# A change to a kernel

A Trainium2 kernel in Tile. Each change is traced through the code before it is run; then its result is given, and at the end why.

## The inputs

From the reference program:

~~~python
D_MODEL = 1024
BATCH = 1
SEQ = 256
DEPTH = 1
DEC_BATCH = 1
DEC_SEQ = 2048
PAST_LEN = 128
GLA_HEADS = 4
GLA_WIDTH = D_MODEL // 2
GLA_DV = GLA_WIDTH // GLA_HEADS
GLA_DK = GLA_DV // 2
GLA_KWIDTH = GLA_HEADS * GLA_DK
GLA_GATE_RANK = 16
GLA_GATE_TAU = 16.0
GLA_CHUNK = 64
SGU_HEADS = 4
SGU_WIDTH = D_MODEL // 4
SGU_HEAD_DIM = SGU_WIDTH // SGU_HEADS
SGU_CHUNK = 128
POOL_WINDOWS = (2, 4, 8, 16)
POOL_GROUPS = len(POOL_WINDOWS)
POOL_WIDTH = D_MODEL // 4
POOL_GROUP_DIM = POOL_WIDTH // POOL_GROUPS
MIX_WIDTH = GLA_WIDTH + SGU_WIDTH + POOL_WIDTH
D_FF = ((8 * D_MODEL // 3 + 127) // 128) * 128
EPS = 1e-6
IN_PARTS = (GLA_KWIDTH, GLA_KWIDTH, GLA_WIDTH, GLA_WIDTH, 2 * GLA_GATE_RANK,
            SGU_WIDTH, SGU_WIDTH, POOL_WIDTH)
IN_WIDTH = sum(IN_PARTS)
IN_SPLITS = tuple(int(s) for s in np.cumsum(IN_PARTS)[:-1])
kernel_name = "hybrid_gla_sgu_pool_encoder"
_first_inputs = setup_inputs
_narrow_inputs = setup_inputs
~~~

The reference program's inputs, by name, type and shape:

~~~text
x_prompt: float32 [1, 256, 1024]
x_sample: float32 [1, 2048, 1024]
norm1_g: float32 [1, 1024]
w_in: float32 [1, 1024, 2336]
gla_gate_w2: float32 [1, 2, 16, 256]
gla_gate_b: float32 [1, 2, 256]
gla_norm_g: float32 [1, 512]
sgu_ln_g: float32 [1, 256]
sgu_ln_b: float32 [1, 256]
sgu_w: float32 [1, 4, 128, 128]
sgu_b: float32 [1, 4, 128]
pool_w: float32 [1, 4, 64, 64]
pool_scale: float32 [1, 256]
w_o: float32 [1, 1024, 1024]
norm2_g: float32 [1, 1024]
w_ffn_in: float32 [1, 1024, 5632]
conv_w: float32 [1, 3, 2816]
conv_b: float32 [1, 2816]
w_ffn_out: float32 [1, 2816, 1024]
norm_f: float32 [1024]
~~~

## The kernel

This version passes the check below. Parts that the changes do not touch are left out, as marked.

~~~python
import heapq
from contextlib import ExitStack
import numpy as np
import concourse.bass as bass
import concourse.tile as tile
from concourse import mybir
from concourse._compat import with_exitstack
F32 = mybir.dt.float32
F32R = mybir.dt.float32r
U8 = mybir.dt.uint8
AF = mybir.ActivationFunctionType
ALU = mybir.AluOpType
PSUM = bass.MemoryType.PSUM
DRAM = bass.MemoryType.DRAM
P = 128
D = 1024
KD = D // P
S_SAMPLE = 2048
S_PROMPT = 256
T = S_SAMPLE + S_PROMPT
NT = T // P
DFF = 2816
NJ = DFF // P
EPS = 1e-6
W1C = 1312
W2C = 1024
NRAW = 4
NAO = 10
NSR = 3
NT1 = 6
NRG = 3
NX = 4
AB = dict(acc=2, sq=1, hh=2, rb=1)
HG = 4
FG = (8, 3, 6, 16, 5, 2)
FF = (3, 2, 4, 3, 1, 0)
GD0 = (2, 2, 2, 5, 2, 2)
GF0 = (1, 1, 1, 2, 1, 1)
GD1 = (2, 2, 2, 2, 2, 2)
GF1 = (1, 1, 1, 2, 1, 1)
HP = (5, 3, 3, 3)
HL = (2, 2)
BM = (12, 9, 1, 6, 3)
MAN = ("DVE", "Activation", "Pool", "SP")
G1 = (0, 512, 896, 1312)
PARTS = (4, 3, 3, 4, 4, 4)
NU = max(PARTS)
CW = 292
C_ID = 0
C_TF = 128
C_TB = 256
C_MF = 384
C_MB = 512
C_CI = 640
C_IW = 642
C_EL = 644
C_ER = 660
C_N = 676
V_G1 = 0
V_SO = 8
V_G2 = 16
V_NF = 24
V_SB = 32
V_CW = 36
V_CB = V_CW + 3 * NJ
V_N = V_CB + NJ
CH = 288
BLOCKS = [
# ... lines 69 to 72 left out
SUPERS = [(12, 4), (8, 4), (16, 2), (4, 4), (0, 4)]
class Pipe:
    def __init__(self):
        self.pos, self.n, self.heap = 0, 0, []
    def add(self, gen, delay=0):
        self.n += 1
        heapq.heappush(self.heap, (self.pos + delay, self.n, gen))
    def step(self):
        at, n, gen = heapq.heappop(self.heap)
        try:
            d = next(gen)
        except StopIteration:
            return
        heapq.heappush(self.heap, (max(at, self.pos) + d, n, gen))
    def tick(self):
        self.pos += 1
        while self.heap and self.heap[0][0] <= self.pos:
            self.step()
    def flush(self):
        while self.heap:
            self.step()
@with_exitstack
def trunk(ctx: ExitStack, tc: tile.TileContext, xT, wa, wb, gw2, gb, rows, wsT, plw, wo, w1, w2, vec, cst, yT):
    nc = tc.nc
    V, SC, GP, TE, SY = nc.vector, nc.scalar, nc.gpsimd, nc.tensor, nc.sync
    const = ctx.enter_context(tc.tile_pool(name="const", bufs=1))
    rawp = ctx.enter_context(tc.tile_pool(name="rawp", bufs=NRAW, side="right"))
    psp = ctx.enter_context(tc.tile_pool(name="psp", bufs=1, space=PSUM))
    dr = ctx.enter_context(tc.tile_pool(name="dr", bufs=1, space=DRAM))
    ctx.enter_context(tc.manual_schedule(engines={mybir.EngineType.PE}))
    def ps(name):
        return psp.tile([P, 512], F32, tag="ps", name=name, bufs=5)
    def pmt(name):
        return psp.tile([P, 512], F32, tag="pm", name=name, bufs=3)
    def rawt(name):
        return rawp.tile([P, 1024], F32, tag="raw", name=name)
    d_q = [dr.tile([P, 512], F32, name=f"dq{i}") for i in range(NT)]
    d_o = [dr.tile([P, 512], F32, name=f"do{i}") for i in range(NT)]
    d_e = [dr.tile([P, 512], F32, name=f"de{i}") for i in range(NT)]
    d_c = [dr.tile([P, 2, 2, P], F32, name=f"dc{i}") for i in range(NT)]
    d_w = [dr.tile([P, KD, P], F32, name=f"dw{c}") for c in range(KD)]
    d_x = {s: dr.tile([P, KD, n * P], F32, name=f"dx{s}") for s, n in SUPERS}
    d_h = {s: dr.tile([P, KD, n * P], F32, name=f"dh{s}") for s, n in SUPERS[:2]}
    d_b = {(b, kk): dr.tile([P, 7, CW], F32, name=f"db{b}_{kk}") for b in range(1, len(BLOCKS)) for kk in range(4)}
    cs = const.tile([P, C_N], F32, name="cs")
    vc = const.tile([P, V_N], F32, name="vc")
    ident = cs[:, C_ID:C_ID + P]
    tri = const.tile([P, 2, P], F32R, name="tri")
    msk = const.tile([P, 2, P], U8, name="msk")
    ones = const.tile([P, P], F32, name="ones")
    V.memset(ones, 1.0)
    mhalf = const.tile([P, 8], F32, name="mhalf")
    V.memset(mhalf, -0.5)
    rr = const.tile([P, NT], F32, name="rr")
    rh = const.tile([P, NT], F32, name="rh")
    cc = const.tile([P, NT, 4], F32, name="cc")
    r2 = const.tile([P, NT], F32, name="r2")
    def split(hi, lo, src, scale=None, eng=None):
        if scale is None:
            SC.activation(hi, src, AF.Copy)
            (eng or V).tensor_tensor(out=lo, in0=src, in1=hi.bitcast(F32), op=ALU.subtract)
        else:
            SC.activation(hi, src, AF.Copy, scale=scale)
            V.scalar_tensor_tensor(out=lo, in0=src, scalar=scale, in1=hi.bitcast(F32),
                                   op0=ALU.mult, op1=ALU.subtract)
    def mm3(out, lh, ll, rhs_h, rhs_l, first, last):
        TE.matmul(out, lh, rhs_h, start=first, stop=False)
        TE.matmul(out, lh, rhs_l, start=False, stop=False)
        TE.matmul(out, ll, rhs_h, start=False, stop=last)
    h4 = lambda t_: t_.rearrange("p (h d) -> p h d", h=4)
    v4 = lambda t_: t_.rearrange("p (h e d) -> p h e d", h=4, e=2)
    pipe, hpipe, hjobs = Pipe(), Pipe(), []
    SC.preload_act_table_set("natural_log_exp_and_others")
    pre = {}
    def pool(name, bufs, side=None):
        return tc.alloc_tile_pool(name=name, bufs=bufs, side=side, reuse_waits="tile")
    xpool = pool("xpool", 2)
    if True:
# ... lines 151 to 154 left out
        wh = [wp.tile([P, 2, W1C], F32R, name=f"wk{k}") for k in range(KD)]
        XW = 16 + P
        PAD = 8
        xs, post = {}, {}
        def load1(i):
            xt = xpool.tile([P, KD, P], F32, tag="xt", name="xt")
            SY.dma_start(out=xt, in_=xT[i])
            xs[i] = [xt]
        def prep1(i):
            xt = xs[i][0]
            xh = xpool.tile([P, KD, P], F32R, tag="xh", name="xh")
            xl = xpool.tile([P, KD, P], F32R, tag="xl", name="xl")
            split(xh, xl, xt)
            sq = sp.tile([P, KD, P], F32, tag="sq", name="sq", bufs=1)
            SC.activation(sq, xt, AF.Square)
            GP.tensor_tensor(out=sq[:, 0:4], in0=sq[:, 0:4], in1=sq[:, 4:8], op=ALU.add)
            GP.tensor_tensor(out=sq[:, 0:2], in0=sq[:, 0:2], in1=sq[:, 2:4], op=ALU.add)
            GP.tensor_tensor(out=sq[:, 0], in0=sq[:, 0], in1=sq[:, 1], op=ALU.add)
            xs[i] = (xh, xl, sq)
        load1(0)
        SY.dma_start(out=vc, in_=vec)
        HW1 = W1C // 2
        for k in range(KD):
            for a in range(2):
                raw = rawt("rawa")
                SY.dma_start(out=raw[:, 0:HW1], in_=wa[k][:, a * HW1:(a + 1) * HW1])
                split(wh[k][:, 0, a * HW1:(a + 1) * HW1], wh[k][:, 1, a * HW1:(a + 1) * HW1], raw[:, 0:HW1],
                      vc[:, V_G1 + k:V_G1 + k + 1])
            if k == 0:
# ... lines 184 to 187 left out
        SY.dma_start(out=cs, in_=cst)
# ... lines 189 to 195 left out
        SY.dma_start(out=zr[96:98, 0:512], in_=gb)
        zw = sp.tile([98, 512], F32R, name="zw", bufs=1)
        SC.activation(zw, zr[:, 0:512], AF.Copy)
        V.tensor_tensor(out=zw[32:64], in0=zr[32:64, 0:512], in1=zw[32:64].bitcast(F32), op=ALU.subtract)
        zl = sp.tile([98, 512], F32R, tag="qd", name="zl", bufs=1)
        V.tensor_tensor(out=zl[96:98], in0=zr[96:98, 0:512], in1=zw[96:98].bitcast(F32), op=ALU.subtract)
        SY.dma_start(out=zw[97:98].bitcast(F32), in_=zl[97:98].bitcast(F32))
        pw = sp.tile([P, 2, P], F32, name="pw", bufs=1)
        SY.dma_start(out=pw, in_=plw)
        NZ = 2
        af = [sp.tile([P, 512], F32, name=f"af{i}", bufs=1) for i in range(NZ)]
        ab = [sp.tile([P, 512], F32, name=f"ab{i}", bufs=1) for i in range(NZ)]
        for t_ in af + ab:
            GP.memset(t_, 0.0)
        lrs = [sp.tile([98, P], F32R, name=f"lrs{i}", bufs=1) for i in range(NZ)]
        for t_ in lrs:
            GP.memset(t_[96:98].bitcast(F32), 1.0)
        def stat1(i):
            pss = ps("pss")
            TE.matmul(pss[:, 0:1], xs[i][2][:, 0], ones[:, 0:1], start=True, stop=True)
            ms = sp.tile([P, 1], F32, tag="ms", name="ms")
            V.tensor_scalar(out=ms, in0=pss[:, 0:1], scalar1=1.0 / D, scalar2=EPS, op0=ALU.mult, op1=ALU.add)
            GP.tensor_tensor(out=rr[:, i:i + 1], in0=ms, in1=mhalf[:, 0:1], op=ALU.pow)
            GP.tensor_scalar(out=rh[:, i:i + 1], in0=rr[:, i:i + 1], scalar1=0.5, scalar2=None, op0=ALU.mult)
        def evac1(i, p1, pm, g):
            c0, c1 = G1[g], G1[g + 1]
            SC.activation(p1[:, c0:c1], pm[g][:, 0:c1 - c0], AF.Copy, scale=rr[:, i:i + 1])
        def main1(tiles):
            p1 = {i: sp.tile([P, W1C], F32, tag="p1", name="p1", bufs=3) for i in tiles}
            pm = {i: [(ps if n else pmt)(f"pm{g}") for g in range(3)] for n, i in enumerate(tiles)}
            def mm(i, k, g):
                xh, xl, _ = xs[i]
                c0, c1 = G1[g], G1[g + 1]
                mm3(pm[i][g][:, 0:c1 - c0], xh[:, k], xl[:, k], wh[k][:, 0, c0:c1], wh[k][:, 1, c0:c1], k == 0, k == KD - 1)
                pipe.tick()
            if tiles[0] in (0, NT - 1):
                for k in range(KD):
# ... lines 233 to 238 left out
                for n, i in enumerate(tiles):
                    for g in (2, 0, 1):
                        evac1(i, p1[i], pm[i], g)
                    pipe.add(post1(i, p1[i]), 2 + 8 * n)
            else:
                i, = tiles
                for g in (2, 0, 1):
                    for k in range(KD):
                        mm(i, k, g)
                        if g == 2 and k == 2:
                            stat1(i)
                    evac1(i, p1[i], pm[i], g)
                    if g == 2:
                        pipe.add(post1(i, p1[i]), 10 if i == 2 else 3)
        state = {}
        def post1(i, p1):
# ... lines 255 to 259 left out
            lr3 = sp.tile([P, 3, 32], F32, tag="lr3", name="lr3", bufs=1)
# ... lines 261 to 268 left out
            xp = sp.tile([P, 2, 2 * PAD + P], F32, tag="xp", name="xp", bufs=3)
# ... lines 270 to 273 left out
            e1 = sp.tile([P, 512], F32, tag="e1", name="e1", bufs=1)
# ... lines 275 to 277 left out
            la = sp.tile([P, 512], F32, tag="la", name="la", bufs=1)
            V.scalar_tensor_tensor(out=la, in0=pz, scalar=0.0, in1=e1, op0=ALU.min, op1=ALU.subtract)
            lah = sp.tile([P, 512], F32R, tag="lah", name="lah", bufs=1)
            lal = sp.tile([P, 512], F32R, tag="lal", name="lal", bufs=1)
# ... lines 282 to 303 left out
            qd = sp.tile([P, 512], F32, tag="qd", name="qd", bufs=1)
            kd = sp.tile([P, 512], F32, tag="kd", name="kd", bufs=1)
            SC.activation(qd, pg, AF.Exp)
            SC.activation(kd, pg, AF.Exp, scale=-1.0)
            ee = sp.tile([P, 4, 2], F32, tag="ee", name="ee")
# ... lines 309 to 322 left out
            qT = sp.tile([P, 512], F32, tag="qT", name="qT")
            kT = sp.tile([P, 512], F32, tag="kT", name="kT", bufs=1)
# ... lines 325 to 331 left out
            if not last_of:
                nx = sp.tile([P, 512], F32, tag="sx", name="sx")
            if first_of:
                SC.activation(nx[0:64], pu[0:64], AF.Copy)
            else:
                sx = state["sx"]
                SC.activation(sx[64:128], pu[64:128], AF.Copy)
                V.tensor_tensor(out=h4(sx), in0=h4(sx), in1=cc[:, i - 1].rearrange("p (h e) -> p h e", e=1).to_broadcast([P, 4, P]),
                                op=ALU.mult)
# ... lines 341 to 346 left out
            for e, at in ((0, a0), (1, a1)):
                pa = ps(f"pa{e}")
                for h in range(4):
                    TE.matmul(pa[:, h * P:(h + 1) * P], kT[64 * e:64 * e + 64, h * P:(h + 1) * P],
                              qT[64 * e:64 * e + 64, h * P:(h + 1) * P], start=True, stop=True)
                V.copy_predicated(h4(at), msk[:, e:e + 1].to_broadcast([P, 4, P]), h4(pa))
            at = sp.tile([P, 512], F32, tag="at", name="at", bufs=1)
# ... lines 354 to 356 left out
            for h in range(4):
                TE.matmul(po[:, h * P:(h + 1) * P], at[:, h * P:(h + 1) * P], vv[:, h], start=True, stop=True)
            os_ = sp.tile([P, 512], F32, tag="os", name="os", bufs=1)
            SC.activation(os_, po, AF.Copy)
            GP.dma_start(out=d_o[i], in_=os_)
        def pool_tile(i, xp, first, last):
            W = 2 * PAD + P
            s2 = sp.tile([P, 2, W], F32, tag="s2", name="s2", bufs=1)
            s4 = sp.tile([P, 2, W], F32, tag="s4", name="s4", bufs=1)
            s8 = sp.tile([P, W], F32, tag="s8", name="s8", bufs=1)
            s16 = sp.tile([P, W], F32, tag="s16", name="s16", bufs=1)
# ... lines 368 to 371 left out
            dd = sp.tile([P, 2, P], F32, tag="dd", name="dd", bufs=1)
            for (r0, b, sw) in ((0, 0, s2[:, 0]), (64, 0, s4[:, 0]), (0, 1, s8), (64, 1, s16)):
# ... lines 374 to 380 left out
                V.scalar_tensor_tensor(out=dd[r, b], in0=sw[r, PAD:PAD + P], scalar=cs[r, C_IW + b:C_IW + b + 1],
                                       in1=xp[r, b, PAD:PAD + P], op0=ALU.mult, op1=ALU.subtract)
            co = sp.tile([P, 2, 2, P], F32R, tag="co", name="co", bufs=1)
            split(co[:, 0], co[:, 1], dd)
            GP.dma_start(out=d_c[i], in_=co.bitcast(F32))
        def wo_prep(c):
# ... lines 387 to 394 left out
            for b in range(2):
                TE.matmul(pf[:, b * P:(b + 1) * P], pw[:, b], rv[:, 6 + b], start=True, stop=True)
            SC.activation(raw[:, 6 * P:8 * P], pf[:, 0:2 * P], AF.Copy)
            GP.dma_start(out=d_w[c], in_=rv)
        for i in range(NT):
# ... lines 400 to 403 left out
            if 2 <= i < 2 + KD:
                pipe.add(wo_prep(i - 2), 1)
            if i >= 12 and len(pre) < NRAW:
                k = len(pre)
                pre[k] = rawt("rawb")
# ... lines 409 to 414 left out
    if True:
# ... lines 416 to 419 left out
        wh = [wp.tile([P, 2, W2C], F32R, name=f"vk{k}") for k in range(KD)]
        ws = wp.tile([P, 4, P], F32, name="ws")
        rw = wp.tile([P, 512], F32, name="rw")
        xs, ld = {}, {}
        ready = pipe.pos + 34
        def hold(d):
            return max(d, ready - pipe.pos)
        def load2(i):
            xt = xpool.tile([P, KD, P], F32, tag="xt", name="xt2")
            SY.dma_start(out=xt, in_=xT[i])
            first_of, last_of = i in (0, 16), i in (15, 17)
            sl = sp2.tile([P, 512], F32, tag="sl", name="sl", bufs=3)
            if last_of:
                GP.memset(sl[64:128], 0.0)
            else:
                SY.dma_start(out=sl[64:128], in_=d_e[i][64:128])
            if first_of:
                GP.memset(sl[0:64], 0.0)
            else:
                SY.dma_start(out=sl[0:64], in_=d_e[i - 1][0:64])
            qT = sp2.tile([P, 512], F32, tag="qT", name="qT2")
            SY.dma_start(out=qT, in_=d_q[i])
            oi = sp2.tile([P, 512], F32, tag="oi", name="oi")
            SY.dma_start(out=oi, in_=d_o[i])
            xh = xpool.tile([P, KD, P], F32R, tag="xh", name="xh2")
            xl = xpool.tile([P, KD, P], F32R, tag="xl", name="xl2")
            split(xh, xl, xt)
            if not last_of:
                pv_ = ld[i + 1][0]
                for h in range(4):
                    V.scalar_tensor_tensor(out=sl[64:128, h * P:(h + 1) * P], in0=pv_[64:128, h * P:(h + 1) * P],
                                           scalar=cc[64:128, i, h:h + 1], in1=sl[64:128, h * P:(h + 1) * P],
                                           op0=ALU.mult, op1=ALU.add)
            xs[i] = (xh, xl)
            ld[i] = (sl, qT, oi)
        def gla2(i, box):
            sl, qT, oi = ld[i]
            po = ps("po2")
            for h in range(4):
                TE.matmul(po[:, h * P:(h + 1) * P], qT[:, h * P:(h + 1) * P], sl[:, h * P:(h + 1) * P], start=True, stop=True)
            V.tensor_tensor(out=oi, in0=po, in1=oi, op=ALU.add)
            sq = sp2.tile([P, 512], F32, tag="sq", name="sq2", bufs=1)
            SC.activation(sq, oi, AF.Square)
            so = sp2.tile([P, 4], F32, tag="so", name="so")
            V.tensor_reduce(out=so, in_=h4(sq), axis=mybir.AxisListType.X, op=ALU.add)
            V.tensor_scalar(out=so, in0=so, scalar1=1.0 / P, scalar2=EPS, op0=ALU.mult, op1=ALU.add)
            GP.tensor_tensor(out=so, in0=so, in1=mhalf[:, 0:4], op=ALU.pow)
            V.tensor_scalar(out=so, in0=so, scalar1=rh[:, i:i + 1], scalar2=None, op0=ALU.mult)
            box["so"] = so
            return
            yield 0
        def sgu2(i, pm, get, t0):
            uv = sp2.tile([P, 512], F32, tag="uv", name="uv")
            SC.activation(uv, pm, AF.Gelu_apprx_tanh, scale=rr[:, i:i + 1])
            bs = sp2.tile([P, 8], F32, tag="bs", name="bs")
            V.bn_stats(out=bs[:, 0:6], in_=uv[:, 256:512])
            mv = sp2.tile([P, 2], F32, tag="mv", name="mv")
            V.bn_aggr(out=mv, in_=bs[:, 0:6])
            V.tensor_scalar(out=mv[:, 1:2], in0=mv[:, 1:2], scalar1=EPS, scalar2=None, op0=ALU.add)
            GP.tensor_tensor(out=mv[:, 1:2], in0=mv[:, 1:2], in1=mhalf[:, 0:1], op=ALU.pow)
            vn = sp2.tile([P, 256], F32, tag="vn", name="vn")
            V.tensor_scalar(out=vn, in0=uv[:, 256:512], scalar1=mv[:, 0:1], scalar2=mv[:, 1:2],
                            op0=ALU.subtract, op1=ALU.mult)
            V.tensor_tensor(out=vn, in0=vn, in1=rw[:, 0:256], op=ALU.mult)
            V.tensor_tensor(out=vn, in0=vn, in1=rw[:, 256:512], op=ALU.add)
            yield 8
            pb = ps("pb")
            for h in range(4):
                TE.matmul(pb[:, h * 64:(h + 1) * 64], ws[:, h], vn[:, h * 64:(h + 1) * 64], start=True, stop=True)
            for h in range(4):
                V.scalar_tensor_tensor(out=uv[:, h * 64:(h + 1) * 64], in0=pb[:, h * 64:(h + 1) * 64],
                                       scalar=vc[:, V_SB + h:V_SB + h + 1], in1=uv[:, h * 64:(h + 1) * 64],
                                       op0=ALU.add, op1=ALU.mult)
            yield hold(4)
            mh, ml = get()
            pt = ps("ptu")
            for b in range(2):
                TE.transpose(pt[:, b * P:(b + 1) * P], uv[:, b * P:(b + 1) * P], ident)
            split(mh[:, 4:6, t0:t0 + P], ml[:, 4:6, t0:t0 + P], pt[:, 0:256].rearrange("p (b t) -> p b t", t=P))
        def gate2(i, pm, box, get, t0):
            oi, so = ld[i][2], box["so"]
            th = sp2.tile([P, 512], F32, tag="th", name="th")
            SC.activation(th, pm, AF.Tanh, scale=rh[:, i:i + 1])
            V.scalar_tensor_tensor(out=th, in0=th, scalar=1.0, in1=pm, op0=ALU.add, op1=ALU.mult)
            for h in range(4):
                V.scalar_tensor_tensor(out=th[:, h * P:(h + 1) * P], in0=oi[:, h * P:(h + 1) * P],
                                       scalar=so[:, h:h + 1], in1=th[:, h * P:(h + 1) * P], op0=ALU.mult, op1=ALU.mult)
            yield hold(6)
            mh, ml = get()
            pt = ps("ptg")
            for b in range(4):
                TE.transpose(pt[:, b * P:(b + 1) * P], th[:, b * P:(b + 1) * P], ident)
            split(mh[:, 0:4, t0:t0 + P], ml[:, 0:4, t0:t0 + P], pt.rearrange("p (b t) -> p b t", t=P))
        def pool2(i, get, t0):
            mh, ml = get()
            SY.dma_start(out=mh[:, 6:8, t0:t0 + P].bitcast(F32), in_=d_c[i][:, 0])
            SY.dma_start(out=ml[:, 6:8, t0:t0 + P].bitcast(F32), in_=d_c[i][:, 1])
            return
            yield
        def main2(i, n, get, t0):
            pipe.add(pool2(i, get, t0), hold(6))
            xh, xl = xs[i]
            box = {}
            pipe.add(gla2(i, box), 2)
            pm = [pmt(f"qm{g}") for g in range(2)]
            def mm(k, g):
                mm3(pm[g], xh[:, k], xl[:, k], wh[k][:, 0, g * 512:(g + 1) * 512], wh[k][:, 1, g * 512:(g + 1) * 512],
                    k == 0, k == KD - 1)
                hpipe.tick()
                pipe.tick()
            if n == 0:
                for k in range(KD):
                    for g in (1, 0):
                        mm(k, g)
                pipe.add(sgu2(i, pm[1], get, t0))
            else:
                for k in range(KD):
                    mm(k, 1)
                pipe.add(sgu2(i, pm[1], get, t0))
                for k in range(KD):
                    mm(k, 0)
            pipe.add(gate2(i, pm[0], box, get, t0))
        def wo_load(c):
            raws = []
            for a in range(2):
                rv = box2["acc"].tile([P, 4, P], F32, tag="wr", name="wr", bufs=2)
                SY.dma_start(out=rv, in_=d_w[c][:, 4 * a:4 * a + 4])
                raws.append(rv)
            oh = box2["o"].tile([P, KD, P], F32R, tag="oh", name="oh")
            ol = box2["o"].tile([P, KD, P], F32R, tag="ol", name="ol")
            return raws, oh, ol
        def wo_split(w, a):
            raws, oh, ol = w
            split(oh[:, 4 * a:4 * a + 4], ol[:, 4 * a:4 * a + 4], raws[a])
        def xr_load(s, m, c):
            xr = box2["o"].tile([P, 4, P], F32, tag="xr", name="xr")
            SY.dma_start(out=xr[:, 0:m], in_=xT[s:s + m, :, c].rearrange("i p t -> p i t"))
            return xr
        def stat2(s, m, acc, alloc):
            pn = ps("pn2")
            for q in range(m):
                o = q % 2 * P
                TE.matmul(pn[:, q:q + 1], acc[q // 2][:, o:o + P], ones[:, 0:1], start=True, stop=True)
            V.tensor_scalar(out=r2[:, s:s + m], in0=pn[:, 0:m], scalar1=1.0 / D, scalar2=EPS, op0=ALU.mult, op1=ALU.add)
            GP.tensor_tensor(out=r2[:, s:s + m], in0=r2[:, s:s + m], in1=mhalf[:, 0:m], op=ALU.pow)
            if s in d_h:
                hjobs.append((s, m))
                if len(hjobs) == 1:
                    hpipe.add(hmake(alloc))
            return
            yield
        def hmake(alloc):
            while hjobs:
                s, m = hjobs[0]
                for o in range(0, m * P, 256):
                    rb = alloc("rb")
                    for q in range(2):
                        i = s + o // P + q
                        SC.activation(rb[:, q * P:(q + 1) * P], ident, AF.Copy, scale=r2[:, i:i + 1])
                    yield 4
                    pr = ps("pr2")
                    TE.matmul(pr[:, 0:256], ones, rb[:, 0:256], start=True, stop=True)
                    SC.activation(rb[:, 0:256], pr[:, 0:256], AF.Copy)
                    h = {}
                    for c in range(KD + 1):
                        if c < KD:
                            h[c] = alloc("hh")[:, 0:256]
                            SY.dma_start(out=h[c], in_=d_x[s][:, c, o:o + 256])
                        if c:
                            V.scalar_tensor_tensor(out=h[c - 1], in0=h[c - 1], scalar=vc[:, V_G2 + c - 1:V_G2 + c],
# ... lines 590 to 592 left out
                        yield HG
                hjobs.pop(0)
        def store(dst, src):
            SY.dma_start(out=dst, in_=src)
            return
            yield
        def out2(s, m, get, between=None):
            mh, ml = get()
            n = m * P
            width = 256
            alloc = atmp if between else lambda name: box2["acc"].tile([P, 256], F32, tag=name, name=name, bufs=AB[name])
            acc = [alloc("acc") for _ in range(0, n, width)]
            nxt = wo_load(0), xr_load(s, m, 0)
            for a in range(2):
                wo_split(nxt[0], a)
            for c in range(KD):
                (_, oh, ol), xr = nxt
                if c + 1 < KD:
                    nxt = [wo_load(c + 1), None]
                pw_ = pmt("pw")
                for k in range(KD):
                    mm3(pw_[:, 0:n], oh[:, k], ol[:, k], mh[:, k, 0:n], ml[:, k, 0:n], k == 0, k == KD - 1)
                    if c + 1 < KD and k == 2:
                        nxt[1] = xr_load(s, m, c + 1)
                    if c + 1 < KD and k in (3, 5):
                        wo_split(nxt[0], k // 2 - 1)
                    (pipe if between else hpipe).tick()
                xf = xr.rearrange("p a t -> p (a t)")[:, 0:n]
                V.tensor_tensor(out=xf, in0=pw_[:, 0:n], in1=xf, op=ALU.add)
                if between and c + 1 < KD:
                    pipe.add(store(d_x[s][:, c], xf), 1)
                else:
                    (SY if between else GP).dma_start(out=d_x[s][:, c], in_=xf)
                for a, o in zip(acc, range(0, n, width)):
                    w = min(width, n - o)
                    if c == 0:
                        SC.activation(a[:, 0:w], xf[:, o:o + w], AF.Square)
                    else:
                        sq = alloc("sq")
                        SC.activation(sq[:, 0:w], xf[:, o:o + w], AF.Square)
                        (V if between else GP).tensor_tensor(out=a[:, 0:w], in0=a[:, 0:w], in1=sq[:, 0:w], op=ALU.add)
            pipe.add(stat2(s, m, acc, alloc), 12)
        box2 = {}
        def getter(s):
            def get():
                if "o" not in box2:
                    s1p.release()
                    box2["acc"] = pool("accp", 2, "right")
                    box2["o"] = pool("s2o", 2, "right")
                if s not in box2:
                    box2[s] = tuple(box2["o"].tile([P, KD, 512], F32R, tag=f"m{a}", name=f"m{a}", bufs=1) for a in "hl")
                return box2[s]
            return get
        seq = [(s, m, i) for s, m in SUPERS for i in reversed(range(s, s + m))]
        load2(seq[0][2])
        for k in range(KD):
            if k not in pre:
                pre[k] = rawt("rawb")
                SY.dma_start(out=pre[k], in_=wb[k])
            split(wh[k][:, 0], wh[k][:, 1], pre[k], vc[:, V_G1 + k:V_G1 + k + 1])
        SY.dma_start(out=ws, in_=wsT)
        SY.dma_start(out=rw, in_=rows.partition_broadcast(P))
        due = None
        for n, (s, m, i) in enumerate(seq):
            if i == s + m - 1:
                get = getter(s)
            if n + 1 < len(seq):
                load2(seq[n + 1][2])
            main2(i, n, get, (i - s) * P)
            if due is not None:
                out2(*due)
                due = None
            if i == s:
                due = (s, m, get)
        pipe.flush()
        s2p.release()
        w2p.release()
        xpool.release()
    with tc.manual_schedule(engines={getattr(mybir.EngineType, n) for n in MAN}):
        fb = pool("fb", 1)
        ft = pool("ft", 1)
        fa = pool("fa", 1)
        def tmp(name):
            return fu.tile([P, CW], F32, tag="t", name=name, bufs=NT1)
        def xtmp(name):
            return ft.tile([P, 2, CW], F32, tag="x", name=name, bufs=NX)
        def atmp(name):
            if name in ("acc", "rb"):
                return ft.tile([P, CW], F32, tag="ac", name=name, bufs=2)
            return ft.tile([P, CW], F32, tag="sq", name=name, bufs=2)
        def begin(gen):
            pipe.add(gen, next(gen))
        def cols_of(segs):
            col, out = 0, []
            for (base, S, s0, n) in segs:
                out.append((col, base, S, s0 - 1, s0 + n + 1))
                col += n + 2
            return col, out
        def load_cols(dst, segs, ks, src):
            for (col, base, S, lo, hi) in cols_of(segs)[1]:
                if lo < 0:
                    zero(dst[:, :, col:col + 1])
                if hi > S:
                    zero(dst[:, :, col + hi - 1 - lo:col + hi - lo])
                for s, m in SUPERS:
                    a, e = max(lo, s * P - base, 0), min(hi, (s + m) * P - base, S)
                    if a < e:
                        o = base - s * P
                        SY.dma_start(out=dst[:, :, col + a - lo:col + e - lo], in_=src[s][:, ks, o + a:o + e])
        def zero(ap):
            GP.memset(ap, 0.0)
        def width_of(blk):
            return max(cols_of(segs)[0] for segs in blk)
        def load_pair(blk, q, kk, src):
            w, segs = width_of(blk), blk[q]
            t = xtmp("xs")
            n = cols_of(segs)[0]
            if n < w:
                zero(t[:, :, n:w])
            load_cols(t, segs, slice(kk, kk + 5, 4), src)
            return t[:, :, 0:w]
        BP = dict(B11=(0, 0), B21=(0, 1), T3=(1, 0), B22=(1, 1), T1=(2, 0), T2=(2, 1), T4=(3, 0))
        PAIRS = ((0, V), (2, V), (1, GP), (3, GP))
        def btiles():
            return [fb.tile([P, 2, 2 if p < 3 else 1, 4, CW], F32R, tag=f"B{p}", name=f"B{p}") for p in range(4)]
        def hprep(blk, box):
            w = box["w"] = width_of(blk)
            B = box["B"] = btiles()
            xs = {0: [load_pair(blk, q, 0, d_h) for q in range(2)]}
            yield 4
            xs[1] = [load_pair(blk, q, 1, d_h) for q in range(2)]
            yield box["wait"]
            def put(n, kk, src, eng=None):
                p, e = BP[n]
                split(B[p][:, 0, e, kk, 0:w], B[p][:, 1, e, kk, 0:w], src, eng=eng)
            for kk in range(4):
                if 1 <= kk < 3:
                    xs[kk + 1] = [load_pair(blk, q, kk + 1, d_h) for q in range(2)]
                h = {(a, q): xs[kk][q][:, a] for q in range(2) for a in range(2)}
                put("B11", kk, h[0, 0])
                V.tensor_tensor(out=h[0, 0], in0=h[0, 1], in1=h[0, 0], op=ALU.subtract)
                GP.tensor_tensor(out=h[0, 1], in0=h[1, 1], in1=h[0, 1], op=ALU.subtract)
                put("B22", kk, h[1, 1])
                GP.tensor_tensor(out=h[1, 1], in0=h[1, 1], in1=h[0, 0], op=ALU.subtract)
                put("B21", kk, h[1, 0])
                GP.tensor_tensor(out=h[1, 0], in0=h[1, 0], in1=h[1, 1], op=ALU.subtract)
                yield HP[0]
                put("T1", kk, h[0, 0])
# ... lines 741 to 746 left out
        def bmake(bi):
# ... lines 748 to 750 left out
            for segs in blk:
                dg = atmp("rb")
                n, cols = cols_of(segs)
                if n < w:
                    zero(dg[:, n:w])
                for (col, base, S, lo, hi) in cols:
                    if lo < 0:
                        zero(dg[:, col:col + 1])
                    if hi > S:
                        zero(dg[:, col + hi - 1 - lo:col + hi - lo])
                    t = max(lo, 0)
                    while t < min(hi, S):
                        i, r = divmod(base + t, P)
                        e = min(t + P - r, hi, S)
                        SC.activation(dg[:, col + t - lo:col + e - lo], ident[:, r:r + e - t], AF.Copy, scale=r2[:, i:i + 1])
                        t = e
                rb.append(dg[:, 0:w])
            yield BM[0]
            pr = [ps("pr3") for _ in range(2)]
            for q in range(2):
                TE.matmul(pr[q][:, 0:w], ones, rb[q], start=True, stop=True)
            for q in range(2):
                SC.activation(rb[q], pr[q][:, 0:w], AF.Copy)
            for kk in range(4):
                x = [load_pair(blk, q, kk, d_x) for q in range(2)]
                yield BM[1]
                for q in range(2):
# ... lines 778 to 793 left out
        def bload(bi, box):
            w = box["w"] = width_of(BLOCKS[bi])
            B = box["B"] = btiles()
            got = {}
            def load(kk, p):
                m = 2 if p < 3 else 1
                got[kk, p] = xtmp("b")[:, 0:m, 0:w]
                SY.dma_start(out=got[kk, p], in_=d_b[bi, kk][:, 2 * p:2 * p + m, 0:w])
            for p, _ in PAIRS:
                load(0, p)
            yield box["wait"]
            for kk in range(4):
                for p, eng in PAIRS:
# ... lines 807 to 816 left out
        def loadw1(i):
            j = i % NJ
            ra, ru = rawt("rawa").rearrange("p (k n) -> p k n", k=KD), rawt("rawu").rearrange("p (k n) -> p k n", k=KD)
            SY.dma_start(out=ra, in_=w1[j][:, 0])
            SY.dma_start(out=ru, in_=w1[j][:, 1])
            rw1[i] = ra, ru
        def comb(out, a, b, o):
            if out is None:
                out = fa.tile([P, 4, P], F32, tag="sr", name="sr", bufs=NSR)
            GP.tensor_tensor(out=out, in0=a, in1=b, op=o)
            return out
        def operands():
            total = len(BLOCKS) * NJ
            def s1_of(i):
                ru = rw1[i][1]
                return comb(None, ru[:, 0:4], ru[:, 4:8], ALU.add)
            s1 = s1_of(0)
            s2 = comb(None, s1, rw1[0][0][:, 0:4], ALU.subtract)
            for i in range(total):
                ra, ru = rw1.pop(i)
                A = fw[i] = {}
                def op(n, src, eng=None):
                    A[n] = fa.tile([P, 2, 4, P], F32R, tag="ao", name=n, bufs=NAO)
                    split(A[n][:, 0], A[n][:, 1], src, eng=eng)
# ... lines 841 to 863 left out
        def astep(n=1):
            for _ in range(n):
                next(ops, None)
        def lead(n, d):
            for _ in range(n):
                astep()
                yield d
        def ffn1(i, j, box, us):
# ... lines 872 to 888 left out
            def add(out, a, b):
                V.tensor_tensor(out=out, in0=a, in1=b, op=ALU.add)
            cw = lambda e: vc[:, V_CW + e * NJ + j:V_CW + e * NJ + j + 1]
            out = us[j] = {}
            def gate(q, a, up, d):
# ... lines 894 to 904 left out
                uh = fu.tile([P, CW - 2], F32R, tag="uh", name="uh", bufs=2 * NU + 2)
                ul = fu.tile([P, CW - 2], F32R, tag="ul", name="ul", bufs=2 * NU + 2)
# ... lines 907 to 930 left out
        def loadw2(job):
            j0, n, c, t = job
            gr[job] = fu.tile([P, NU, P], F32, tag="rg", name="rg", bufs=NRG)[:, 0:n]
            SY.dma_start(out=gr[job], in_=w2[c][:, j0:j0 + n])
        def prepw2(job):
            rv, n = gr.pop(job), job[1]
            gh = fu.tile([P, NU, P], F32R, tag="gh", name="gh", bufs=2)
            gl = fu.tile([P, NU, P], F32R, tag="gl", name="gl", bufs=2)
            gw[job] = gh, gl
            SC.activation(gh[:, 0:n], rv, AF.Copy)
            yield 2
            V.tensor_tensor(out=gl[:, 0:n], in0=rv, in1=gh[:, 0:n].bitcast(F32), op=ALU.subtract)
        def before(jobs):
            yield 1
            loadw2(jobs[0])
            loadw2(jobs[1])
            yield 12
            begin(prepw2(jobs[0]))
            yield 5
            begin(prepw2(jobs[1]))
            yield 2
            loadw2(jobs[2])
            loadw2(jobs[3])
        def sqadd(acc, src, no, g=None):
            if acc[1]:
                s = atmp("sq")[:, 0:no]
                SC.activation(s, src, AF.Square)
                yield 2
                (GP if g is None else V).tensor_tensor(out=acc[0], in0=acc[0], in1=s, op=ALU.add)
            else:
                SC.activation(acc[0], src, AF.Square)
                acc[1] = True
            if g is not None:
                SC.activation(src, src, AF.Copy, scale=g)
        def ffn2(jobs, t, sel, xs, us, no, accs=None, scaled=False):
            j0, n, c, _ = jobs[t]
            gh, gl = gw.pop(jobs[t])
# ... lines 968 to 985 left out
        def load2f(segs, q, w):
            x2 = fu.tile([P, KD, CW], F32, tag=f"x2{q}", name="x2")
            n = cols_of(segs)[0]
            if n < w:
                zero(x2[:, :, n:w])
            load_cols(x2, segs, slice(0, KD), d_x)
            return x2
        def finish(blk, q, xs, no, acc, gaps, nxt=None):
# ... lines 994 to 1001 left out
            r = ft.tile([P, 4], F32, tag="rt", name="rt", bufs=2)
# ... lines 1003 to 1025 left out
        def starts_of(no):
            return list(range(0, no - P + 1, P)) + [no - P]
        def last_norm(blk, q, xs, no, acc):
# ... lines 1029 to 1037 left out
            r = ft.tile([P, 4], F32, tag="rt", name="rt", bufs=2)
# ... lines 1039 to 1058 left out
        starts = [sum(PARTS[:q]) for q in range(len(PARTS))]
        box = {"wait": 8}
        loadw1(0)
        loadw1(1)
# ... lines 1063 to 1070 left out
        xs = {q: load2f(segs, q, box["w"]) for q, segs in enumerate(BLOCKS[0])}
# ... lines 1072 to 1106 left out
                    def nxt(q=q, nx=nx, segs=BLOCKS[bi + 1][q], w=nbox["w"]):
                        nx[q] = load2f(segs, q, w)
# ... lines 1109 to 1135 left out
def kernel(**inputs):
# ... lines 1137 to 1162 left out
    so = np.concatenate([g["gla_norm_g"][0], np.ones(256, f), g["pool_scale"][0]])
# ... lines 1164 to 1170 left out
    args = [nc.dram_tensor(f"in_{n}", a.shape, mybir.dt.from_np(a.dtype), kind="ExternalInput").ap() for n, a in arrays.items()]
    y = nc.dram_tensor("out_y", (P, KD, T), F32, kind="ExternalOutput").ap()
# ... lines 1173 to 1180 left out
~~~

## The check

Each version is built for the chip and then run in the instruction-level simulator with its race detector on. The run must end, and the outputs must be finite and agree with the reference within bounds. A version can fail by a data race, a semaphore race, a deadlock, NaN or inf, wrong values, a read of memory that it has not written, or a refusal by the build. The simulator fills memory that was never written with NaN and refuses most reads of bytes that still belong to an earlier tile. Tile gives a tile its slot at its first write; tiles of one tag take their slots in the order in which the code first writes them, while other ready work may be reordered; a deadlock over slots is found when the kernel is built.

## Change 1, to the kernel above

~~~diff
--- before.py
+++ after.py
@@ -32,6 +32,7 @@
 NX = 4
 AB = dict(acc=2, sq=1, hh=2, rb=1)
 HG = 4
+S2 = (8, 2, 1)
 FG = (8, 3, 6, 16, 5, 2)
 FF = (3, 2, 4, 3, 1, 0)
 GD0 = (2, 2, 2, 5, 2, 2)
@@ -141,7 +142,7 @@
         TE.matmul(out, ll, rhs_h, start=False, stop=last)
     h4 = lambda t_: t_.rearrange("p (h d) -> p h d", h=4)
     v4 = lambda t_: t_.rearrange("p (h e d) -> p h e d", h=4, e=2)
-    pipe, hpipe, hjobs = Pipe(), Pipe(), []
+    pipe, hpipe, opipe, hjobs = Pipe(), Pipe(), Pipe(), []
     SC.preload_act_table_set("natural_log_exp_and_others")
     pre = {}
     def pool(name, bufs, side=None):
@@ -443,73 +444,95 @@
             SY.dma_start(out=oi, in_=d_o[i])
             xh = xpool.tile([P, KD, P], F32R, tag="xh", name="xh2")
             xl = xpool.tile([P, KD, P], F32R, tag="xl", name="xl2")
-            split(xh, xl, xt)
+            xs[i] = (xh, xl)
+            ld[i] = (sl, qT, oi)
+            yield S2[0]
+            SC.activation(xh, xt, AF.Copy)
+            yield S2[1]
+            V.tensor_tensor(out=xl, in0=xt, in1=xh.bitcast(F32), op=ALU.subtract)
+            yield S2[2]
             if not last_of:
                 pv_ = ld[i + 1][0]
                 for h in range(4):
                     V.scalar_tensor_tensor(out=sl[64:128, h * P:(h + 1) * P], in0=pv_[64:128, h * P:(h + 1) * P],
                                            scalar=cc[64:128, i, h:h + 1], in1=sl[64:128, h * P:(h + 1) * P],
                                            op0=ALU.mult, op1=ALU.add)
-            xs[i] = (xh, xl)
-            ld[i] = (sl, qT, oi)
         def gla2(i, box):
             sl, qT, oi = ld[i]
             po = ps("po2")
             for h in range(4):
                 TE.matmul(po[:, h * P:(h + 1) * P], qT[:, h * P:(h + 1) * P], sl[:, h * P:(h + 1) * P], start=True, stop=True)
+            yield 1
             V.tensor_tensor(out=oi, in0=po, in1=oi, op=ALU.add)
+            yield 1
             sq = sp2.tile([P, 512], F32, tag="sq", name="sq2", bufs=1)
             SC.activation(sq, oi, AF.Square)
+            yield 1
             so = sp2.tile([P, 4], F32, tag="so", name="so")
             V.tensor_reduce(out=so, in_=h4(sq), axis=mybir.AxisListType.X, op=ALU.add)
             V.tensor_scalar(out=so, in0=so, scalar1=1.0 / P, scalar2=EPS, op0=ALU.mult, op1=ALU.add)
+            yield 1
             GP.tensor_tensor(out=so, in0=so, in1=mhalf[:, 0:4], op=ALU.pow)
+            yield 2
             V.tensor_scalar(out=so, in0=so, scalar1=rh[:, i:i + 1], scalar2=None, op0=ALU.mult)
             box["so"] = so
-            return
-            yield 0
         def sgu2(i, pm, get, t0):
             uv = sp2.tile([P, 512], F32, tag="uv", name="uv")
             SC.activation(uv, pm, AF.Gelu_apprx_tanh, scale=rr[:, i:i + 1])
+            yield 1
             bs = sp2.tile([P, 8], F32, tag="bs", name="bs")
             V.bn_stats(out=bs[:, 0:6], in_=uv[:, 256:512])
             mv = sp2.tile([P, 2], F32, tag="mv", name="mv")
             V.bn_aggr(out=mv, in_=bs[:, 0:6])
             V.tensor_scalar(out=mv[:, 1:2], in0=mv[:, 1:2], scalar1=EPS, scalar2=None, op0=ALU.add)
+            yield 1
             GP.tensor_tensor(out=mv[:, 1:2], in0=mv[:, 1:2], in1=mhalf[:, 0:1], op=ALU.pow)
+            yield 2
             vn = sp2.tile([P, 256], F32, tag="vn", name="vn")
             V.tensor_scalar(out=vn, in0=uv[:, 256:512], scalar1=mv[:, 0:1], scalar2=mv[:, 1:2],
                             op0=ALU.subtract, op1=ALU.mult)
             V.tensor_tensor(out=vn, in0=vn, in1=rw[:, 0:256], op=ALU.mult)
             V.tensor_tensor(out=vn, in0=vn, in1=rw[:, 256:512], op=ALU.add)
-            yield 8
+            yield 4
             pb = ps("pb")
             for h in range(4):
                 TE.matmul(pb[:, h * 64:(h + 1) * 64], ws[:, h], vn[:, h * 64:(h + 1) * 64], start=True, stop=True)
+            yield 1
             for h in range(4):
                 V.scalar_tensor_tensor(out=uv[:, h * 64:(h + 1) * 64], in0=pb[:, h * 64:(h + 1) * 64],
                                        scalar=vc[:, V_SB + h:V_SB + h + 1], in1=uv[:, h * 64:(h + 1) * 64],
                                        op0=ALU.add, op1=ALU.mult)
-            yield hold(4)
+            yield hold(3)
             mh, ml = get()
             pt = ps("ptu")
             for b in range(2):
                 TE.transpose(pt[:, b * P:(b + 1) * P], uv[:, b * P:(b + 1) * P], ident)
-            split(mh[:, 4:6, t0:t0 + P], ml[:, 4:6, t0:t0 + P], pt[:, 0:256].rearrange("p (b t) -> p b t", t=P))
+            yield 1
+            hi, src = mh[:, 4:6, t0:t0 + P], pt[:, 0:256].rearrange("p (b t) -> p b t", t=P)
+            SC.activation(hi, src, AF.Copy)
+            yield 1
+            V.tensor_tensor(out=ml[:, 4:6, t0:t0 + P], in0=src, in1=hi.bitcast(F32), op=ALU.subtract)
         def gate2(i, pm, box, get, t0):
-            oi, so = ld[i][2], box["so"]
+            oi = ld[i][2]
             th = sp2.tile([P, 512], F32, tag="th", name="th")
             SC.activation(th, pm, AF.Tanh, scale=rh[:, i:i + 1])
+            yield 1
             V.scalar_tensor_tensor(out=th, in0=th, scalar=1.0, in1=pm, op0=ALU.add, op1=ALU.mult)
+            yield 1
+            so = box["so"]
             for h in range(4):
                 V.scalar_tensor_tensor(out=th[:, h * P:(h + 1) * P], in0=oi[:, h * P:(h + 1) * P],
                                        scalar=so[:, h:h + 1], in1=th[:, h * P:(h + 1) * P], op0=ALU.mult, op1=ALU.mult)
-            yield hold(6)
+            yield hold(4)
             mh, ml = get()
             pt = ps("ptg")
             for b in range(4):
                 TE.transpose(pt[:, b * P:(b + 1) * P], th[:, b * P:(b + 1) * P], ident)
-            split(mh[:, 0:4, t0:t0 + P], ml[:, 0:4, t0:t0 + P], pt.rearrange("p (b t) -> p b t", t=P))
+            yield 1
+            hi, src = mh[:, 0:4, t0:t0 + P], pt.rearrange("p (b t) -> p b t", t=P)
+            SC.activation(hi, src, AF.Copy)
+            yield 1
+            V.tensor_tensor(out=ml[:, 0:4, t0:t0 + P], in0=src, in1=hi.bitcast(F32), op=ALU.subtract)
         def pool2(i, get, t0):
             mh, ml = get()
             SY.dma_start(out=mh[:, 6:8, t0:t0 + P].bitcast(F32), in_=d_c[i][:, 0])
@@ -530,6 +553,8 @@
             if n == 0:
                 for k in range(KD):
                     for g in (1, 0):
+                        if g and k + 2 < KD:
+                            w2prep(k + 2)
                         mm(k, g)
                 pipe.add(sgu2(i, pm[1], get, t0))
             else:
@@ -616,13 +641,14 @@
                         nxt[1] = xr_load(s, m, c + 1)
                     if c + 1 < KD and k in (3, 5):
                         wo_split(nxt[0], k // 2 - 1)
+                    opipe.tick()
                     (pipe if between else hpipe).tick()
                 xf = xr.rearrange("p a t -> p (a t)")[:, 0:n]
                 V.tensor_tensor(out=xf, in0=pw_[:, 0:n], in1=xf, op=ALU.add)
-                if between and c + 1 < KD:
-                    pipe.add(store(d_x[s][:, c], xf), 1)
+                if c + 1 < KD:
+                    opipe.add(store(d_x[s][:, c], xf), 1)
                 else:
-                    (SY if between else GP).dma_start(out=d_x[s][:, c], in_=xf)
+                    SY.dma_start(out=d_x[s][:, c], in_=xf)
                 for a, o in zip(acc, range(0, n, width)):
                     w = min(width, n - o)
                     if c == 0:
@@ -630,7 +656,7 @@
                     else:
                         sq = alloc("sq")
                         SC.activation(sq[:, 0:w], xf[:, o:o + w], AF.Square)
-                        (V if between else GP).tensor_tensor(out=a[:, 0:w], in0=a[:, 0:w], in1=sq[:, 0:w], op=ALU.add)
+                        V.tensor_tensor(out=a[:, 0:w], in0=a[:, 0:w], in1=sq[:, 0:w], op=ALU.add)
             pipe.add(stat2(s, m, acc, alloc), 12)
         box2 = {}
         def getter(s):
@@ -644,20 +670,25 @@
                 return box2[s]
             return get
         seq = [(s, m, i) for s, m in SUPERS for i in reversed(range(s, s + m))]
-        load2(seq[0][2])
-        for k in range(KD):
+        def w2prep(k):
             if k not in pre:
                 pre[k] = rawt("rawb")
                 SY.dma_start(out=pre[k], in_=wb[k])
             split(wh[k][:, 0], wh[k][:, 1], pre[k], vc[:, V_G1 + k:V_G1 + k + 1])
+        for _ in load2(seq[0][2]):
+            pass
+        for k in range(2):
+            w2prep(k)
         SY.dma_start(out=ws, in_=wsT)
         SY.dma_start(out=rw, in_=rows.partition_broadcast(P))
         due = None
         for n, (s, m, i) in enumerate(seq):
             if i == s + m - 1:
                 get = getter(s)
+            if n == 1:
+                ctx.enter_context(tc.manual_schedule(engines={getattr(mybir.EngineType, e) for e in MAN}))
             if n + 1 < len(seq):
-                load2(seq[n + 1][2])
+                pipe.add(load2(seq[n + 1][2]))
             main2(i, n, get, (i - s) * P)
             if due is not None:
                 out2(*due)
@@ -668,7 +699,7 @@
         s2p.release()
         w2p.release()
         xpool.release()
-    with tc.manual_schedule(engines={getattr(mybir.EngineType, n) for n in MAN}):
+    if True:
         fb = pool("fb", 1)
         ft = pool("ft", 1)
         fa = pool("fa", 1)
~~~

### Trace

1. Hunks in order.
- `S2 = (8, 2, 1)`: delays only. `opipe`: a third `Pipe`.
- `load2` becomes a generator: DMAs first, then xh on ScalarE, xl on VectorE, then the sl chain. It touches tags xt, xh, xl, sl, qT, oi.
- `gla2`, `sgu2`, `gate2`: yields between engine steps. `split` is written out by hand for mh and ml. `box["so"]` is read later. Tags ps, pm, sq and mv live longer.
- `main2`: `w2prep(k + 2)` inside the n == 0 loop (raw, wh).
- `out2`: stores of d_x go through `opipe` or SY; the square sum moves from GpSimd to VectorE.
- Driver: `w2prep`, `pipe.add(load2(...))`, and manual order for DVE, Activation, Pool and SP from n == 1 on instead of after the flush.

2. Are xs and ld filled before use? Let p be the pipe position when tile i's main2 begins. load2(next) is added at p. Tick p+1 issues the DMAs and sets xs and ld; p+9 writes xh, p+11 xl, p+12 the sl chain. main2 ticks 16 times, so all is emitted by p+12 and main2(next) reads at p+16. Tile 15 is drained by `for _ in load2(seq[0][2])`. The chain needs `ld[i + 1][0]`, set a whole main2 earlier. Closed.

3. Is `box["so"]` set before gate2 reads it? gla2 is added with delay 2 and runs at p+2, 3, 4, 5, 6, 8; the box is set at p+8. gate2 is added after 16 ticks and reads at p+19. Closed by those counts.

4. wh under `w2prep`: k = 0, 1 are prepared before the loop. At n == 0, `for g in (1, 0)` meets g = 1 first, so k = 0 prepares 2, k = 5 prepares 7, and k = 6 and 7 prepare none. Each wh[k] is written two k ahead of its matmul. raw has 4 slots; pre[0..3] came from phase 1 (or are made here), and rawb for k = 4 needs the slot that the split of k = 0 gives back, which is emitted earlier. Closed.

5. Manual order can deadlock where a first write waits for a release emitted later. Candidate: oi. sp2's definition is left out; the explicit `bufs=1` and `bufs=3` elsewhere suggest a default of 2. SY's load of the next oi at p+1 then needs the slot of oi[i+1], read by gate2(i+1) at p+3. That edge runs backward in emission. Does VectorE at p+3 need any SY work after that DMA? Its inputs are Tanh (p+1, emitted before load2, since gate2 entered the heap first), pm and so. VectorE work at p+2 is sgu2's product from pb, a PE matmul whose inputs are ready. hmake's VectorE step reads h[c-1], loaded at least four hpipe ticks earlier, hence ahead of the blocked DMA. SY waits without a cycle.

6. qT (same assumed default): qT[i+1] was read by gla2 in the previous main2, so a slot is free at p+1. xt: the tile two back was last read by its xl subtraction, a main2 earlier. Both close.

7. sl has 3 slots. Order: 15, 14, ..., 8, 17, 16, 7. When load2(7) writes sl at main2(16)'s first tick, tile 8 is still needed by load2(7)'s own chain and 16 by gla2(16) at p+2. Does a slot remain? Tile 17's readers are gla2(17) and load2(16)'s chain, both emitted in main2(17), so its slot is free. Strict rotation would hand out tile 8's slot and make a cycle inside load2(7) under any scheduling, with the old code too; Tile's allocator draws from a free pool, so the 17 slot serves.

8. pm, 3 slots. At main2(i), qm0(i+1) is live until p+2; qm1(i+1) was read by Gelu at p-7 (at main2(14), qm1(15) only at p+1). qm1(i) is written first at p and finds a slot; qm0(i) at p+8. During `out2`, the pipe does not tick (`between` is None, so hpipe ticks), so qm0 stays live through all eight c. pw has the other two slots, each read by the VectorE add directly after its matmuls. Closed.

9. ps, 5 slots. Around ready = p0+34: pb(14) is allocated at 33 and read at 34; ptu and ptg of tile 15 come at 34, with SC at 35 and VectorE at 36; po2(13) at 34 is read at 35. That is four at once. ptu(14) comes at 37 and ptg(14) at 39, after those reads. In steady state ptu lives p+5 to p+7 and ptg p+7 to p+9. Fits, hidden phase 1 remnants aside.

10. th and uv across the hold: th15 at 17, th14 at 33, th13 at 49; th15's transposes come at 34. uv13 at 41 finds uv15 released at 34. so[i] is written at p+5, the next at p+21. Two slots suffice; sq, with one, is written at p+4 and read at p+5.

11. opipe: store(c) is added with delay 1 after the k loop; c+1's first `opipe.tick()` issues it. c = 7 is stored directly, so all eight are emitted before stat2 (delay 12) starts hmake's reads of d_x. xr_load(c+1) at k == 2 reuses xr[c-1], whose store went out at k == 0 of c on SY itself, and whose Square came earlier. wr tiles of c were split at k = 3, 5 of c-1, before wo_load(c+1). No backward edge.

12. The square sum on VectorE: sq in accp has one buffer; the second Square waits for the first add, emitted before it. Operands are fp32 in SBUF, legal. The hand-written splits give VectorE one PSUM input (src) and one SBUF input; the Trainium skill allows at most one tensor input from PSUM.

13. Do mh and ml finish before out2? For i == s, gate2's transposes come at p+7, SC at p+8, VectorE at p+9 of the next main2; sgu2 ends at p+7; pool2 came earlier. out2 follows p+16. After the last tile, `pipe.flush()` finishes them. Closed.

14. s1p is released in `get`, first called at ready through the holds; tick counts before it are unchanged. What is left of post1(17) now runs under manual order from p0+17; its one-buffer tags (kT, at) could form backward edges. Those lines are partly left out, so this stays open. hmake's remaining lines and the final out2 with `between` are left out as well; its opipe ticks are printed.

15. The manual context entered on `ctx` unwinds before the PE one and the pools, last in first out. It nests inside the PE context as the old `with` did.

16. Weighing: no printed line gives wrong bytes, and data dependencies stay in emission order. The riskiest access is the oi load at p+1, waiting on VectorE at p+3; gate2's heap position and hmake's loads at least four ticks earlier keep it acyclic. The leading failure would be a slot deadlock from post1 leftovers under manual order. The forecast is a pass.

Verdict before the run: it passes the check (chance of passing: 70 in 100).

### Result

The version deadlocked.

~~~text
DeadlockException: Deadlock detected!
Tile mh_4629 (needed by I-4631, InstDMACopy from kernel.py::538) is waiting for a slot of tag 'mh' (without tag= or offset=, a tile's tag is its name) of pool 's2o' (bufs=1); all of that tag's slots are held by mh_4331.
If the tiles on a line above must be live at the same time, raise bufs= for their tag or give some of them another tag.
  line 1204, in kernel: with tile.TileContext(nc) as tc:
~~~

## Trying a fix

The message says that mh_4629, first written by I-4631, the DMA at line 538 in pool2, waits for the single mh slot in s2o, held by mh_4331. For the first tile of a new super, main2 adds pool2 with hold(6), so SY gets this write at p+6. The previous super's out2, the last reader of the old mh, is called only after all 16 ticks. Its wo_load and xr_load DMAs are also on SY, now queued behind the blocked write, so its matmuls cannot run and free the slot. The change's manual_schedule at n == 1 fixed this order; before, SY could reorder. One repair is to emit pool2 after out2. bufs=2 would cost another 16 KiB per partition for each of mh and ml, so delaying pool2 to p+17 is chosen.

~~~diff
--- before.py
+++ after.py
@@ -541,5 +541,5 @@
             yield
         def main2(i, n, get, t0):
-            pipe.add(pool2(i, get, t0), hold(6))
+            pipe.add(pool2(i, get, t0), hold(17))
             xh, xl = xs[i]
             box = {}
~~~

out2 does not tick pipe, so position p+17 falls after it, in the next main2, with that tile's load2 popping first. sgu2 and gate2 also reach new mh writes only after p+16. A super's last pool2 still precedes its own out2 by 15 ticks, or comes in the flush; the first get stays at ready. No space is added. The leftover post1 generator and the unprinted tail under manual order may hide another deadlock, but a pass is likelier. Chance of passing: 72 in 100.

The patched version passed the check.

The run confirms that emitting the DMA after `out2` clears the deadlock, and that nothing hidden behind it fails the check; the patched version was not run on a chip. It cures the fault for the check. Given up: every unheld `pool2` now comes 11 ticks later, though only a super's first tile needs it. The forecast's "that tile's load2" is wrong: `load2(seq[n + 1][2])` loads the tile after it.

## Why change 1 failed

The rule comes from the code and the message: one slot for mh, and a queue kept in emission order. On such a queue, a first write that waits for a slot must come after everything on that queue that the slot's last readers still need.

On a chip. The build stops while the instructions are being ordered, so no program exists and nothing reaches a chip.

On a chip. The build stops while the instructions are being ordered, so no program exists and nothing reaches a chip.

The trace in hindsight. No step counted tags mh and ml. Step 13 came closest: "pool2 came earlier" asked only whether the current super's mh was complete before its own `out2`, and took an early write as safe. It did not ask whose slot that write needs. `bufs=1` in `getter`, `hold(6)` against sixteen ticks, and `out2(*due)` printed after `main2` give the answer.

Step 11 ended "No backward edge" after comparing `out2`'s SY loads only with `out2`'s own stores, squares and splits; `pool2`'s DMA stood ahead of them on SY. Step 16's "data dependencies stay in emission order" missed that the slot dependency runs backward. Step 5 asked the right question, but for oi only.

Step 14 left the `post1` leftovers open and step 16 ranked them as the likeliest failure; the patched version leaves them alone and passes, so the build found no deadlock there.

To carry over. When a queue is moved from free to manual order, find for each tag, whatever its `bufs`, the first writes on that queue that must wait for a slot, and check that everything on it that the last readers of the slot's earlier tile need was emitted earlier. Count pipe ticks across super boundaries, not only within one tile.
